# A change to a kernel

A Trainium2 kernel in Tile. Each change is traced through the code before it is run; then its result is given, and at the end why.

## The inputs

From the reference program:

~~~python
D_MODEL = 1024
BATCH = 1
SEQ = 256
DEPTH = 1
CHUNK = 64
D_CONV = D_MODEL
CONV_WIDTH = 31
D_SGU = D_MODEL
SGU_BLOCK = 128
SGU_GROUPS = 8
SGU_GROUP_DIM = D_SGU // SGU_GROUPS
D_IN = 2 * D_CONV + 2 * D_SGU + 2 * D_MODEL
SPLITS = (D_CONV, 2 * D_CONV, 2 * D_CONV + 2 * D_SGU, 2 * D_CONV + 2 * D_SGU + D_MODEL)
N_EXPERTS = 32
TOP_K = 4
D_EXPERT = D_MODEL
SWIGLU_LIMIT = 7.0
SWIGLU_ALPHA = 1.702
MOE_BLOCK = 128
LN_EPS = 1e-5
DEEPNORM_ALPHA = float((2 * DEPTH) ** 0.25)
DEEPNORM_BETA = float((8 * DEPTH) ** -0.25)
RET_WIDTH = D_MODEL
RET_HEADS = 8
RET_HEAD_DIM = RET_WIDTH // RET_HEADS
RET_CHUNK = 128
ROPE_BASE = 10000.0
LRU_WIDTH = D_MODEL
LRU_BLOCKS = 8
LRU_BLOCK_DIM = LRU_WIDTH // LRU_BLOCKS
LRU_C = 8.0
CONV_WIDTH_2 = 4
MIX_WIDTH = RET_WIDTH + LRU_WIDTH
IN_SPLITS = (RET_WIDTH, 2 * RET_WIDTH, 3 * RET_WIDTH, 4 * RET_WIDTH, 4 * RET_WIDTH + LRU_WIDTH)
IN_WIDTH = 4 * RET_WIDTH + 2 * LRU_WIDTH
NORM_EPS = 1e-6
DEPTH_3 = 2
N_MIXERS = 2
def setup_inputs(seed=0):
    out = dict(first_inputs(seed))
    for name, value in second_inputs(seed + 1).items():
        if name != "x":
            out[name + "_2"] = value
    for name, value in third_inputs(seed + 2).items():
        if name != "x":
            out[name + "_3"] = value
    return out
def setup_inputs(seed=0):
    import zlib
    import numpy as np
    out = dict(_drawn_inputs(seed))
    spreads = {}
    factors = {'b_in': 6.262,
     'conv_b': 8.0,
     'ln_a_g': 7.749,
     'ln_a_b': 8.0,
     'b_a': 8.0,
     'ln_v_g': 8.0,
     'ln_v_b': 8.0,
     'b_s': 4.489,
     'b_b': 8.0,
     'b_out': 3.607,
     'b_router': 7.708,
     'b_gu': 5.667,
     'b_dn': 8.0,
     'conv_b_2': 2.85,
     'gate_a_b_2': 33.825,
     'gate_x_b_2': 8.0,
     'gla_norm_3': 5.39,
     'gla_head_gain_3': 37.019,
     's5_norm_3': 48.888,
     's5_lam_re_3': 64.0,
     's5_lam_im_3': 32.232,
     's5_log_dt_3': 32.832,
     's5_b_re_3': 45.808,
     's5_b_im_3': 45.088,
     's5_c_re_3': 44.368,
     's5_c_im_3': 45.592,
     's5_b_glu_3': 59.282,
     'final_norm_3': 30.79}
    for name, (base, spread) in spreads.items():
        noise = np.random.default_rng([zlib.crc32(name.encode()), seed]).standard_normal(out[name].shape)
        drawn = base * np.exp(spread * noise) if base else spread * noise
        out[name] = __import__('jax').numpy.asarray(drawn.astype(out[name].dtype))
    for name, factor in factors.items():
        out[name] = (out[name] * factor).astype(out[name].dtype)
    return out
~~~

## The kernel

This version passes the check below. Parts that the changes do not touch are left out, as marked.

~~~python
import math
from contextlib import ExitStack
import numpy as np
import concourse.bass as bass
import concourse.tile as tile
from concourse import mybir
from concourse.masks import make_identity
F32 = mybir.dt.float32
F32R = mybir.dt.float32r
I32 = mybir.dt.int32
U32 = mybir.dt.uint32
AF = mybir.ActivationFunctionType
# ... lines 13 to 16 left out
P = 128
T = 256
# ... lines 19 to 26 left out
_a, _b, _c = list(range(1, 8)), list(range(8, 16)), list(range(16, 32))
# ... lines 28 to 47 left out
class Stream:
    def __init__(self, K, ctx, name, plan, nw, nh):
        self.K, self.plan, self.nw, self.ahead = K, plan, nw, nh - 1
        self.wp = ctx.enter_context(K.tc.tile_pool(name=f"wp_{name}", bufs=nw, reuse_waits="tile"))
        self.hl = ctx.enter_context(K.tc.tile_pool(name=f"hl_{name}", bufs=nh, reuse_waits="tile"))
        self.tiles, self.used = [], 0
# ... lines 54 to 56 left out
    def load(self):
        K, plan = self.K, self.plan
        while len(self.tiles) < len(plan) and len(self.tiles) < self.used + self.nw:
# ... lines 60 to 62 left out
            for rows, src in srcs:
                shp = [src.shape[i] for i in range(1, len(src.shape))]
# ... lines 65 to 69 left out
                K.nc.sync.dma_start(o, src)
# ... lines 71 to 80 left out
    def split(self):
        K, nc = self.K, self.K.nc
# ... lines 83 to 94 left out
        hi = self.hl.tile([P, 2, 512], F32R, tag="wh", name="wh")
        lo = self.hl.tile([P, 2, 512], F32R, tag="wl", name="wl")
        nc.scalar.activation(hi, w[:, k0:k0 + 2], AF.Copy)
        K.lo_engine().tensor_sub(lo, w[:, k0:k0 + 2], hi.bitcast(F32))
# ... lines 99 to 111 left out
class Kern:
    def __init__(self, tc, I, out):
        self.tc, self.nc, self.I, self.out = tc, tc.nc, I, out
# ... lines 115 to 117 left out
    def tick(self):
        for item in list(self.bg):
# ... lines 120 to 131 left out
    def background(self, gen, n):
        item = (gen, n)
        self.bg.append(item)
        return item
    def setup(self, ctx):
        tc, nc, I = self.tc, self.nc, self.I
        self.cst = ctx.enter_context(tc.tile_pool(name="cst", bufs=1))
        self.sm = ctx.enter_context(tc.tile_pool(name="sm", bufs=2))
        self.dr = ctx.enter_context(tc.tile_pool(name="dr", bufs=1, space=DRAM))
        self.pd = ctx.enter_context(tc.tile_pool(name="pd", bufs=4, space=PSUM))
# ... lines 142 to 159 left out
    def act_pool(self, ctx, name, bufs, nb4=2):
# ... lines 161 to 163 left out
    def a8(self, name, dt=F32, shape=(P, 8, T), bufs=None):
        return self.ap.tile(list(shape), dt, tag="a8", name=name, bufs=self.n8)
    def stream(self, ctx, name, plan, nw, nh):
        self.ws = Stream(self, ctx, name, plan, nw, nh)
# ... lines 168 to 172 left out
        ps = [self.pd.tile([P, 512], F32, tag="pd", name="pt") for _ in range(2)]
# ... lines 174 to 189 left out
        ps = [self.pd.tile([P, 2, T], F32, tag="pd", name="pt") for _ in range(2)]
# ... lines 191 to 219 left out
    def ln_rows(self, src, dst, eps=LN_EPS):
        nc = self.nc
        st = self.sm.tile([P, 2, 6], F32, tag="bst", name="bst")
        for h in range(2):
            nc.vector.bn_stats(st[:, h], src[:, h * 512:(h + 1) * 512])
        mv = self.sm.tile([P, 2], F32, tag="bmv", name="bmv")
        nc.vector.bn_aggr(mv, st.rearrange("p a b -> p (a b)"))
# ... lines 227 to 235 left out
        bufs = {None: self.nb4, "a8": self.n8}.get(tag) if pool is None else None
# ... lines 237 to 242 left out
    def to_T(self, xn, xh, xl, g=None, b=None, nchunk=8, perm=False, keep=None):
        nc = self.nc
        for k in range(0, nchunk, 2):
# ... lines 246 to 249 left out
            for q in range(2):
# ... lines 251 to 258 left out
                if b is None:
                    nc.scalar.activation(oh, pi, AF.Copy, scale=gg)
# ... lines 261 to 264 left out
                else:
                    v = keep[:, kk] if keep is not None else self.ap.tile([P, T], F32, tag="tv", name="tv")
                    nc.vector.tensor_scalar(v, pi, gg, b(kk), op0=ALU.mult, op1=ALU.add)
                    nc.scalar.activation(oh, v, AF.Copy)
                    nc.vector.tensor_sub(ol, v, oh.bitcast(F32))
    def block1(self, ctx):
        nc, I = self.nc, self.I
# ... lines 272 to 283 left out
        self.stream(ctx, "block1", plan, 9, 3)
# ... lines 285 to 306 left out
        xn = self.a8("xn", shape=(P, 2, D))
# ... lines 308 to 310 left out
        for k in range(0, 8, 2):
# ... lines 312 to 315 left out
            nc.scalar.activation(xnT[:, k:k + 2], ps, AF.Copy)
# ... lines 317 to 331 left out
            v = self.ap.tile([P, T], F32, tag="tv", name="tv")
# ... lines 333 to 348 left out
        for n in range(2):
# ... lines 350 to 354 left out
                s = self.ap.tile([P, T], F32, tag="tv", name="sg")
# ... lines 356 to 359 left out
            if n == 0:
                self.lo_cycle = [nc.gpsimd] * 5 + [nc.vector]
                taps = self.background(conv_taps(), 7)
# ... lines 363 to 365 left out
        v = self.a8("v", shape=(P, 2, D))
# ... lines 367 to 388 left out
        def mix():
            for g in range(8):
# ... lines 391 to 393 left out
                t1 = self.ap.tile([P, 2, P], F32, tag="tv", name="tmix")
                bs = bsb[:, g * P:(g + 1) * P]
                nc.vector.tensor_add(t1, ps, bs[:, None, :].to_broadcast([P, 2, P]))
                nc.vector.tensor_mul(t1, t1, u[:, g].rearrange("p (n i) -> p n i", n=2))
                t1f = t1.rearrange("p n i -> p (n i)")
                nc.scalar.activation(ybh[:, g], t1f, AF.Copy)
                nc.vector.tensor_sub(ybl[:, g], t1f, ybh[:, g].bitcast(F32))
                yield
        mixing = self.background(mix(), 1)
# ... lines 403 to 415 left out
        def conv_norm():
# ... lines 417 to 420 left out
            nc.scalar.activation(mean, pm, AF.Copy, scale=1.0 / D)
# ... lines 422 to 431 left out
            for k in range(0, 8, 2):
                nc.vector.tensor_mul(conv[:, k:k + 2], conv[:, k:k + 2], r[:, None, :].to_broadcast([P, 2, T]))
                for kk in (k, k + 1):
                    t1 = self.ap.tile([P, T], F32, tag="tv", name="ya")
                    nc.scalar.activation(t1, conv[:, kk], AF.Silu, scale=self.V("ln_a_g", kk), bias=self.V("ln_a_b", kk))
                    nc.scalar.activation(yah[:, kk], t1, AF.Copy)
                    nc.vector.tensor_sub(yal[:, kk], t1, yah[:, kk].bitcast(F32))
                yield
        norm = self.background(conv_norm(), 1)
# ... lines 441 to 451 left out
        xb = self.a8("xb", shape=(P, 2, D))
# ... lines 453 to 455 left out
        for n in range(2):
            def ev_a(m, ps, n=n):
                c = 4 * n + m
                t1 = self.ap.tile([P, T], F32, tag="tv", name="tm")
                nc.vector.scalar_tensor_tensor(t1, ps, self.V("b_a", c), ga[:, c], op0=ALU.add, op1=ALU.mult)
                nc.gpsimd.tensor_add(t1, t1, gb[:, c])
                nc.scalar.activation(mh[:, c], t1, AF.Copy)
                nc.vector.tensor_sub(ml[:, c], t1, mh[:, c].bitcast(F32))
            self.dense_tr([(yah, yal, 0)], 8, ev_a)
        p1g, p1b = self.rowb("post1_g", eng=nc.sync), self.rowb("post1_b", eng=nc.sync)
        rr = self.a8("rr", shape=(P, 2, D))
# ... lines 467 to 476 left out
    def moe(self, ctx):
        tc, nc, I = self.tc, self.nc, self.I
# ... lines 479 to 491 left out
        for k in range(0, 8, 2):
# ... lines 493 to 496 left out
            nc.scalar.activation(h2T[:, k:k + 2], ps, AF.Copy)
# ... lines 498 to 587 left out
        nc.scalar.activation(AWT, pt, AF.Copy)
# ... lines 589 to 603 left out
        for t in range(2):
            for n in range(2):
                pb = self.px.tile([P, 512], F32, tag="px", name="pb")
                nc.tensor.matmul(pb, AWT[:, 1, t], bdn[:, n * 512:(n + 1) * 512], start=True, stop=True)
                nc.scalar.activation(y[:, t, n * 512:(n + 1) * 512], pb, AF.Copy)
# ... lines 609 to 631 left out
        def gather(r, J):
# ... lines 633 to 638 left out
            for k0 in range(0, 8, per):
# ... lines 640 to 645 left out
                nc.scalar.activation(xg[:, k0:k0 + n, :M], pg, AF.Copy)
# ... lines 647 to 654 left out
            nc.scalar.activation(cT, pt, AF.Copy)
# ... lines 656 to 659 left out
            ps = [self.pd.tile([P, 512], F32, tag="pd", name="pgu") for _ in range(npt)]
# ... lines 661 to 697 left out
        def down_product(J, act, td):
# ... lines 699 to 701 left out
            for h0 in range(0, nh, 4):
# ... lines 703 to 706 left out
                nc.scalar.activation(aT[:, h0:h0 + n], pt, AF.Copy)
# ... lines 708 to 715 left out
        def down(r, J, act, td, cT):
            po = down_product(J, act, td)
            ob = m2.tile([P, 2, 512], F32, tag="act", name="ob", bufs=3)
            for n in range(2):
                nc.scalar.activation(ob[:, n], po[n], AF.Copy)
# ... lines 721 to 784 left out
                    ps = [self.pd.tile([P, 512], F32, tag="pd", name="pgu") for _ in range(4)]
# ... lines 786 to 806 left out
    def split_T(self, src, oh, ol, lo_eng=None):
        nc = self.nc
        nc.scalar.activation(oh, src, AF.Copy)
# ... lines 810 to 817 left out
    def block2(self, ctx):
        tc, nc, I = self.tc, self.nc, self.I
# ... lines 820 to 845 left out
        xn = self.a8("xn", shape=(P, 2, D))
# ... lines 847 to 855 left out
        for n in range(2):
            def ev_x(m, ps, n=n):
                c = 4 * n + m
                nc.scalar.activation(xlp[:, c, 3:3 + T], ps, AF.Copy)
# ... lines 860 to 865 left out
        gw = self.a8("gw", shape=(P, 16, P))
# ... lines 867 to 891 left out
        rec = self.background(recurrence(), 1)
        v = self.a8("v", shape=(P, 2, D))
        for n in range(2):
            def ev_v(t, ps, n=n):
                nc.scalar.activation(v[:, t, n * 512:(n + 1) * 512], ps, AF.Copy)
            self.dense_tok(hs, 8, ev_v)
        qk = []
        for nm in ("qT", "kT"):
            dst = self.a8(nm, shape=(P, 4, 2, T))
            for n in range(2):
                def ev_q(i, ps, n=n, dst=dst):
                    t1 = ap.tile([P, 2, T], F32, tag="rot", name="rot")
                    t2 = ap.tile([P, 2, T], F32, tag="rot", name="rot")
                    nc.vector.tensor_mul(t1, ps, cs)
                    nc.vector.tensor_mul(t2, ps, sc)
                    pr = 2 * n + i
                    nc.vector.tensor_sub(dst[:, pr, 0], t1[:, 0], t1[:, 1])
# ... lines 909 to 912 left out
        self.finish(rec)
        def retention():
            po = None
            for h in range(8):
# ... lines 917 to 925 left out
                st = ap.tile([P, 384], F32, tag="st", name="st", bufs=3)
                nc.vector.tensor_mul(st[:, 0:256], ps[:, 0:256], dec)
                nc.vector.tensor_mul(st[:, 256:384], ps[:, 256:384], dec[:, 0:P])
# ... lines 929 to 931 left out
                nc.tensor.matmul(po[0][:, h % 4], st[:, 0:P], v[:, 0, vh], start=True, stop=True)
                nc.tensor.matmul(po[1][:, h % 4], st[:, P:T], v[:, 0, vh], start=True, stop=False)
                nc.tensor.matmul(po[1][:, h % 4], st[:, 256:384], v[:, 1, vh], start=False, stop=True)
# ... lines 935 to 947 left out
        ret = self.background(retention(), 1)
        ylh, yll = self.a8("ylh", F32R), self.a8("yll", F32R)
        for n in range(2):
            def ev_gl(m, ps, n=n):
                c = 4 * n + m
                t1 = ap.tile([P, T], F32, tag="tv", name="sgl")
                nc.scalar.activation(t1, ps, AF.Silu)
                nc.vector.tensor_mul(t1, t1, xc[:, c])
                self.split_T(t1, ylh[:, c], yll[:, c])
            self.dense_tr(hs, 8, ev_gl)
        self.finish(ret)
        for n in range(2):
            def ev_gr(t, ps, n=n):
                s_ = slice(n * 512, (n + 1) * 512)
                t1 = ap.tile([P, 512], F32, tag="rot", name="sgr")
                nc.scalar.activation(t1, ps, AF.Silu)
                nc.vector.tensor_mul(v[:, t, s_], v[:, t, s_], t1)
# ... lines 965 to 972 left out
        sn = self.a8("sn", shape=(P, 2, D))
# ... lines 974 to 977 left out
    def gla(self, ctx):
        tc, nc, I = self.tc, self.nc, self.I
# ... lines 980 to 984 left out
        xn = self.a8("xn", shape=(P, 2, D))
# ... lines 986 to 988 left out
        wrs = self.a8("wrs", F32R, shape=(P, 2, 8, P))
# ... lines 990 to 1002 left out
        rT = ap.tile([16, T], F32, tag="tv", name="rT")
# ... lines 1004 to 1007 left out
        mn, ab, bc = (ap.tile(list(sh4), F32, tag="g4", name=n_, bufs=6) for n_ in ("mn", "ab", "bc"))
        en, qg, kg = (ap.tile(list(sh4), F32, tag="g4", name=n_, bufs=6) for n_ in ("en", "qg", "kg"))
# ... lines 1010 to 1041 left out
        gates = self.background(gate_chain(), 1)
# ... lines 1043 to 1047 left out
        v = [self.a8(f"v{t}", shape=(P, 2 * D)) for t in range(2)]
        z = [self.a8(f"z{t}", shape=(P, 2 * D)) for t in range(2)]
        for n in range(4):
            def ev_v(t, ps, n=n):
                nc.scalar.activation(v[t][:, n * 512:(n + 1) * 512], ps, AF.Copy)
# ... lines 1053 to 1060 left out
        for t in range(2):
# ... lines 1062 to 1070 left out
            nc.scalar.activation(keT[:, t], pk, AF.Copy)
# ... lines 1072 to 1103 left out
        for n in range(4):
# ... lines 1105 to 1108 left out
            chain = self.background(head(n), 2)
# ... lines 1110 to 1120 left out
    def to_T2(self, z, off, xh, xl, g):
        nc = self.nc
        for k in range(0, 8, 2):
# ... lines 1124 to 1128 left out
            for q in range(2):
# ... lines 1130 to 1133 left out
                nc.scalar.activation(oh, pi, AF.Copy, scale=g(kk))
                nc.vector.scalar_tensor_tensor(ol, pi, g(kk), oh.bitcast(F32), op0=ALU.mult, op1=ALU.subtract)
    def s5_prep(self, pool):
        tc, nc, I = self.tc, self.nc, self.I
# ... lines 1138 to 1144 left out
        self.s5_n8 = self.cst.tile([P, 16, 2, 4], F32, name="s5_n8")
        pt_ = lambda shape, name, tag=None: pp.tile(shape, F32, name=name, **({"tag": tag} if tag else {}))
# ... lines 1147 to 1160 left out
        dt, lr, li, er, kq, r, s1, s2_, co, t1 = (w[:, i] for i in range(10))
# ... lines 1162 to 1181 left out
        V.tensor_scalar(t1, co, -2.0, 1.0, op0=ALU.mult, op1=ALU.add)
        V.tensor_mul(pw[:, 1, 0], er, t1)
        V.tensor_mul(pw[:, 1, 1], er, s1)
        V.tensor_mul(t1, er, co)
        V.tensor_scalar(s2_, er, -1.0, None, op0=ALU.add)
        V.scalar_tensor_tensor(s2_, t1, -2.0, s2_, op0=ALU.mult, op1=ALU.add)
        yield
        V.tensor_mul(den, lre, lre)
        V.tensor_mul(t1, lim, lim)
        V.tensor_add(den, den, t1)
        V.reciprocal(den, den)
        V.tensor_mul(cr, s2_, lre)
        V.tensor_mul(t1, pw[:, 1, 1], lim)
        V.tensor_add(cr, cr, t1)
# ... lines 1196 to 1198 left out
        V.tensor_mul(t1, s2_, lim)
        V.tensor_sub(ci, ci, t1)
        V.tensor_mul(ci, ci, den)
        yield
        ta, tb = lr, li
        for o in range(2, 9):
            a, b = o // 2, o - o // 2
            V.tensor_mul(ta, pw[:, a, 0], pw[:, b, 0])
            V.tensor_mul(tb, pw[:, a, 1], pw[:, b, 1])
            V.tensor_sub(pw[:, o, 0], ta, tb)
            V.tensor_mul(ta, pw[:, a, 0], pw[:, b, 1])
            V.tensor_mul(tb, pw[:, a, 1], pw[:, b, 0])
            V.tensor_add(pw[:, o, 1], ta, tb)
            yield
        V.tensor_scalar(pw[:, :, 2], pw[:, :, 1], -1.0, None, op0=ALU.mult)
        p8 = lambda c: pw[:, 8, c].rearrange("p (q m) -> p m q", q=4)
        for dst, c0, c1 in ((self.s5_l8, 0, 0), (self.s5_n8, 2, 1)):
            G.tensor_copy(dst[:, :, 0], p8(c0))
            G.tensor_copy(dst[:, :, 1], p8(c1))
        yield
        def step(i):
            q, b = divmod(i, 4)
            ms = slice(16 * q + 4 * b, 16 * q + 4 * b + 4)
            bc = pp.tile([P, 4, 4, 16], F32, tag="bc", name="bc", bufs=2)
            nc.sync.dma_start(bc, I["s5_bc"][i])
            br, bi, ce, cf = (bc[:, j] for j in range(4))
            Bb = pt_([P, 2, 4, 16], "Bb")
            bt = pt_([P, 4, 16], "bt")
            wide = lambda a_: a_[:, ms, None].to_broadcast([P, 4, 16])
            for o, (a0, a1, op) in enumerate((((br, cr), (bi, ci), ALU.subtract), ((bi, cr), (br, ci), ALU.add))):
                V.tensor_mul(Bb[:, o], a0[0], wide(a0[1]))
                V.tensor_mul(bt, a1[0], wide(a1[1]))
                V.tensor_tensor(Bb[:, o], Bb[:, o], bt, op=op)
            bk = blk[i % 2]
            for g2 in range(2):
                rows = slice(64 * g2, 64 * g2 + 64)
                V.tensor_copy(bk[rows, :, :, 16 * g2:16 * g2 + 16], Bb[rows].rearrange("p c r i -> p r c i"))
            yield
            def expand(dst, x0, x1, m0, neg):
                t_ = pt_([P, 4, 8, 16], "et", "et")
                xb = lambda x: x[:, :, None, :].to_broadcast([P, 4, 8, 16])
                pb = lambda c: pw[:, m0:m0 + 8, c, ms].rearrange("p j r -> p r j")[:, :, :, None].to_broadcast([P, 4, 8, 16])
                for c, (c0, c1, op) in enumerate(((0, 1, ALU.subtract), (2, 0, ALU.subtract) if neg else (1, 0, ALU.add))):
                    o = dst[:, :, c].rearrange("p r (j i) -> p r j i", i=16)
                    G.tensor_tensor(t_, xb(x1), pb(c1), op=ALU.mult)
                    G.tensor_tensor(o, xb(x0), pb(c0), op=ALU.mult)
                    G.tensor_tensor(o, o, t_, op=op)
                    yield
            bl = pt_([P, 4, 2, P], "bl", "bl")
            yield from expand(bl, Bb[:, 0], Bb[:, 1], 1, False)
            bo = pt_([P, 4, 2, 2, 64], "bo")
            for r0 in range(0, 4, 2):
                pt = self.px.tile([P, 2, 2, P], F32, tag="px", name="pbl")
                for k in range(4):
                    nc.tensor.transpose(pt[:, k // 2, k % 2], bl[:, r0 + k // 2, k % 2], self.ident)
                for k in range(2):
                    nc.scalar.activation(bo[:, r0 + k].rearrange("p g c n -> p c g n"),
                                         pt[:, k].rearrange("p c (g n) -> p c g n", g=2), AF.Copy)
            nc.sync.dma_start(self.Bd[b, q // 2, :, q % 2], bo.rearrange("p r g c n -> p (r g) (c n)"))
            yield
            cm = pt_([P, 4, 2, P], "cm")
            yield from expand(cm, ce, cf, 0, True)
            for g2 in range(2):
                for c in range(2):
                    nc.sync.dma_start(self.Cd[b, q // 2, 64 * c:64 * c + 64, q % 2, g2:8:2], cm[64 * g2:64 * g2 + 64, :, c])
            pk = self.px.tile([P, P], F32, tag="px", name="pkt")
            for r in range(4):
                for c in range(2):
                    nc.tensor.matmul(pk[32 * r:32 * r + 32], bk[:, r, c], cm[:, r, c], start=c == 0, stop=c == 1)
            kt = ks[i % 2]
            nc.scalar.activation(kt[:, 7:15].rearrange("p t i -> p (t i)"), pk, AF.Copy)
            V.tensor_add(kt[:, 7], kt[:, 7], dd[:, i])
            nc.sync.dma_start(self.Kd[b, q].rearrange("g i t o -> (g i) (t o)"), kt.rearrange("p t i -> p (t i)"))
            yield
        for i in range(16):
            yield from step(i)
    def plan_s5(self):
        I = self.I
        def taps(b, h):
            return [(slice(16 * jr, 16 * jr + 16),
                     bass.AP(tensor=self.Kd.tensor, offset=self.Kd.offset + (32 * b + 16 * h) * 3840 + 16 * jr,
                             ap=[[240, 16], [3840, 16], [1, P]])) for jr in range(8)]
        bd = lambda b: [("r", self.Bd[b, h]) for h in range(2)]
# ... lines 1282 to 1288 stand in the diff
        tc, nc, I = self.tc, self.nc, self.I
# ... lines 1290 to 1296 stand in the diff
        ws.prime()
        hx = b16("hx", F32R, shape=(P, 2, 8, T))
        hh, hl = hx[:, 0], hx[:, 1]
        self.to_T(xn, hh, hl, g=lambda k: self.V("s5_norm", k))
        hs = [(hh, hl, 0)]
        vv = b16("vv", shape=(P, 32, 8, 16))
        for q in range(4):
            def ev_u(t, ps, q=q):
                for jl in range(4):
                    jr = 7 - (4 * t + jl)
                    o = vv[32 * q:32 * q + 32, :, jr]
                    i_ = ps[32 * jl:32 * jl + 32].rearrange("p (g i) -> p g i", i=16)
                    if jl % 2:
                        nc.vector.tensor_copy(o, i_)
                    else:
                        nc.scalar.activation(o, i_, AF.Copy)
            self.dense_tok(hs, 8, ev_u)
        U = b16("U", shape=(P, 32, P))
        for g0 in range(0, 32, 4):
            pt = self.px.tile([P, 4, P], F32, tag="px", name="pu")
            for i in range(4):
                nc.tensor.transpose(pt[:, i], vv[:, g0 + i].rearrange("p j i -> p (j i)"), self.ident)
            if g0 % 8:
                nc.vector.tensor_copy(U[:, g0:g0 + 4], pt)
            else:
                nc.scalar.activation(U[:, g0:g0 + 4], pt, AF.Copy)
        zr = b16("zr", shape=(P, 16, 2, P))
        for b in range(4):
            bm = [t_.rearrange("p (q g m) -> p q g m", q=2, g=8) for t_ in ws.raws(2)]
            for r0 in range(0, 4, 2):
                pz = self.pd.tile([P, 2, 2, 2, 64], F32, tag="pd", name="pz")
                for r in range(2):
                    for g2 in range(2):
                        g = 2 * (r0 + r) + g2
                        for q in range(4):
                            nc.tensor.matmul(pz[32 * q:32 * q + 32, r, :, g2], U[:, 8 * b + g, 32 * q:32 * q + 32],
                                             bm[q // 2][:, q % 2, g], start=True, stop=True)
                o = zr[:, 4 * b + r0:4 * b + r0 + 2].rearrange("p r c m -> p (r c m)")
                i_ = pz.rearrange("p r c g n -> p (r c g n)")
                if r0:
                    nc.vector.tensor_copy(o, i_)
                else:
                    nc.scalar.activation(o, i_, AF.Copy)
        zin = b16("zin", shape=(P, 32, P))
        for m0 in range(0, 16, 2):
            pt = self.px.tile([P, 4, 4, 32], F32, tag="px", name="pzt")
            for i in range(4):
                nc.tensor.transpose(pt[:, i].rearrange("p q n -> p (q n)"), zr[:, m0 + i // 2, i % 2], self.ident)
            o = zin[:, :, 8 * m0:8 * m0 + 16].rearrange("p n (a q) -> p a q n", q=4)
            if m0 % 4:
# ... lines 1347 to 1387 stand in the diff
            t_ = [a_.rearrange("p (q g m) -> p q g m", q=2, g=8) for a_ in ws.raws(4)]
            cm, wm = t_[:2], t_[2:]
            Y = ap.tile([P, 8, 8, 16], F32, tag="Y", name="Y", bufs=2)
            for g0 in range(0, 8, 4):
                py = self.px.tile([P, 4, P], F32, tag="px", name="py")
                for i in range(4):
                    g = g0 + i
                    for q in range(4):
                        nc.tensor.matmul(py[32 * q:32 * q + 32, i], U[:, 8 * b + g, 32 * q:32 * q + 32],
                                         wm[q // 2][:, q % 2, g], start=True, stop=False)
                    for q in range(4):
                        nc.tensor.matmul(py[32 * q:32 * q + 32, i], st2[:, 8 * b + g, q], cm[q // 2][:, q % 2, g],
                                         start=False, stop=True)
                nc.vector.tensor_copy(Y[:, :, g0:g0 + 4], py.rearrange("p g (j i) -> p j g i", i=16))
            for j0 in range(0, 8, 4):
                pt = self.px.tile([P, 4, P], F32, tag="px", name="pyt")
                for j in range(4):
                    nc.tensor.transpose(pt[:, j], Y[:, j0 + j].rearrange("p g i -> p (g i)"), self.ident)
                dst = yT[:, 4 * b:4 * b + 4, 32 * j0:32 * j0 + P].rearrange("p q (j n) -> p j q n", n=32)
                nc.scalar.activation(dst, pt.rearrange("p j (q n) -> p j q n", n=32), AF.Gelu_apprx_tanh)
            s_ = slice(4 * b, 4 * b + 4)
# ... lines 1409 to 1417 stand in the diff
        ys = [(yh, yl, 0), (yh, yl, 8)]
        y3h, y3l = b16("y3h", F32R), b16("y3l", F32R)
        for n in range(4):
            def ev_g(m, ps, n=n):
                c = 4 * n + m
                t1 = ap.tile([P, T], F32, tag="tv", name="sg")
                nc.scalar.activation(t1, ps, AF.Sigmoid, bias=self.V("b_glu", c))
                nc.vector.tensor_mul(t1, t1, yT[:, 4 * m + n])
                nc.gpsimd.tensor_mul(t1, t1, zs[:, c])
                self.split_T(t1, y3h[:, c], y3l[:, c])
            self.dense_tr(ys, 16, ev_g)
        fg = b16("fg", shape=(P, D))
        self.nc.sync.dma_start(fg, bass.AP(tensor=I["rows"].tensor, offset=I["rows"][ROWS.index("final_norm")].offset,
                                           ap=[[0, P], [1, D]]))
        for n in range(2):
            def ev_o(t, ps, n=n):
                s_ = slice(n * 512, (n + 1) * 512)
                nc.vector.tensor_add(x[:, t, s_], ps, x[:, t, s_])
            self.dense_tok([(y3h, y3l, 0), (y3h, y3l, 8)], 16, ev_o)
        sn = b16("sn", shape=(P, 2, D))
        for t in range(2):
            self.rms_rows(x[:, t], sn[:, t])
            nc.vector.tensor_mul(x[:, t], sn[:, t], fg)
            dst = bass.AP(tensor=self.out.tensor, offset=self.out.offset + 4 * t * D, ap=[[D, 4], [8 * D, 32], [1, D]])
            nc.sync.dma_start(dst, x[:, t])
    def rsqrt_wide(self, ps, scale, eps_tile):
        nc = self.nc
        v = self.ap.tile([P, T], F32, tag="tv", name="rw_v")
        nc.vector.tensor_scalar(v, ps, scale, LN_EPS, op0=ALU.mult, op1=ALU.add)
        s = self.ap.tile([P, T], F32, tag="tv", name="rw_s")
        nc.scalar.activation(s, v, AF.Sqrt)
        r = self.ap.tile([P, T], F32, tag="rw", name="rw_r", bufs=1)
        nc.vector.reciprocal(r, s)
        nc.vector.tensor_mul(s, r, r)
        nc.vector.tensor_mul(s, s, v)
        nc.vector.tensor_scalar(s, s, -0.5, 1.5, op0=ALU.mult, op1=ALU.add)
        nc.vector.tensor_mul(r, r, s)
        return r
def tile512(w):
    K, N = w.shape
    a = w.reshape(K // 1024, 8, P, N // 512, 512).transpose(3, 0, 2, 1, 4)
    return np.ascontiguousarray(a if K > 1024 else a[:, 0])
def layout(i):
    f = {k: np.asarray(v) for k, v in i.items()}
    z = {}
    col = lambda v: v.reshape(-1, P).T
    parts = dict(c=col(f["c"][0]), b_in=col(f["b_in"][0]), conv_w=col(f["conv_w"][0].reshape(-1)),
                 conv_b=col(f["conv_b"][0]), ln_a_g=col(f["ln_a_g"][0]), ln_a_b=col(f["ln_a_b"][0]),
                 b_a=col(f["b_a"][0]), b_b=col(f["b_b"][0]), norm_in_g=col(f["norm_in_g_2"]),
                 conv_w_2=col(f["conv_w_2"].reshape(-1)), conv_b_2=col(f["conv_b_2"]),
                 gate_a_b=col(f["gate_a_b_2"].reshape(-1)), gate_x_b=col(f["gate_x_b_2"].reshape(-1)),
                 lru_lambda=col(f["lru_lambda_2"]), gla_norm=col(f["gla_norm_3"][0]),
                 b_gate=col(f["gla_b_gate_3"][0]), head_gain=np.tile(col(f["gla_head_gain_3"][0]), (1, 4)),
                 s5_norm=col(f["s5_norm_3"][0]), b_glu=col(f["s5_b_glu_3"][0]))
    z["pv"] = np.ascontiguousarray(np.concatenate([parts[n] for n in PV], 1))
    rows = dict(b_v=f["b_in"][0, 3072:4096], ln_v_g=f["ln_v_g"][0], ln_v_b=f["ln_v_b"][0], b_out=f["b_out"][0],
                post1_g=f["post1_g"][0], post1_b=f["post1_b"][0], post2_g=f["post2_g"][0],
                post2_b=f["post2_b"][0], norm_out_g=f["norm_out_g_2"], final_norm=f["final_norm_3"],
                b_s=f["b_s"][0].reshape(-1))
    z["rows"] = np.stack([rows[n] for n in ROWS])
    z["x"] = f["x"][0]
    z["b_mod"] = f["b_mod"][0].reshape(12, 512)
    z["w_mod"] = np.ascontiguousarray(f["w_mod"][0].reshape(8, P, 3, 2048).transpose(2, 0, 1, 3))
    for n in ("w_in", "w_a", "w_b", "w_out"):
        z[n] = tile512(f[n][0])
    z["w_router"] = np.ascontiguousarray(f["w_router"][0].reshape(8, P, NE).transpose(1, 0, 2))
    z["b_router"] = f["b_router"]
    z["w_gu"] = np.ascontiguousarray(f["w_gu"][0].reshape(NE, 4, 2, P, 2 * D).transpose(0, 1, 3, 2, 4))
    z["w_dn"] = np.ascontiguousarray(f["w_dn"][0].reshape(NE, 2, 4, P, D).transpose(0, 1, 3, 2, 4))
    z["b_gu"], z["b_dn"] = f["b_gu"][0], f["b_dn"][0]
    w = f["w_in_2"]
    def pairs(a):
        return a.reshape(D, 4, 2, 2, 64).transpose(0, 1, 3, 2, 4).reshape(D, D)
    z["w_in_2"] = tile512(np.concatenate(
        [w[:, 4096:5120], pairs(w[:, 0:1024]), pairs(w[:, 1024:2048]), w[:, 2048:4096], w[:, 5120:6144]], 1))
    z["w_out_2"] = tile512(f["w_out_2"])
    z["gate_w"] = np.ascontiguousarray(
        np.concatenate([f["gate_a_w_2"], f["gate_x_w_2"]], 0).transpose(1, 0, 2))
    inv = np.float32(10000.0) ** (-np.arange(0, P, 2, dtype=np.float32) / np.float32(P))
    ang = (np.arange(T, dtype=np.float32)[None, :] * inv.astype(np.float32)[:, None]).astype(np.float64)
    z["cossin"] = np.ascontiguousarray(np.tile(np.stack([np.cos(ang), np.sin(ang)], 1), (2, 1, 1)).astype(np.float32))
    rel = np.arange(T)[None, :] - np.arange(P)[:, None]
    lg = np.log1p(-np.exp2(-5.0 - np.arange(8)))
    z["decay"] = np.ascontiguousarray((np.where(rel >= 0, np.exp(np.maximum(rel, 0)[None] * lg[:, None, None]), 0.0)
                                       * P ** -0.5).transpose(1, 0, 2).astype(np.float32))
    w = f["gla_w_in_3"][0]
    z["gla_w_in"] = tile512(w[:, :5120])
    wr = np.zeros((D, P), np.float32)
    wr[:, :16] = w[:, 5120:]
    z["gla_w_r"] = np.ascontiguousarray(wr.reshape(8, P, P).transpose(1, 0, 2))
    z["gla_w_gate_up"] = f["gla_w_gate_up_3"][0]
    z["gla_w_out"] = tile512(f["gla_w_out_3"][0])
    s_, c_ = np.arange(P)[:, None], np.arange(P)[None, :]
    z["gla_mask"] = ((s_ <= c_) & (s_ // 64 == c_ // 64)).astype(np.int32)
    z["s5_w_in"] = tile512(f["s5_w_in_3"][0])
    wg = f["s5_w_glu_3"][0].reshape(4, 4, P, 2 * D).transpose(1, 0, 2, 3).reshape(2 * D, 2 * D)
    z["s5_w_glu"] = tile512(wg)
    z["s5_w_out"] = tile512(f["s5_w_out_3"][0])
    pl = lambda a: a.reshape(64, 2, 64, *a.shape[2:]).transpose(1, 2, 0, *range(3, a.ndim + 1)).reshape(P, 64, *a.shape[2:])
    ldt = np.ascontiguousarray(np.broadcast_to(f["s5_log_dt_3"][0][:, None], (P, 64)))
    z["s5_lam"] = np.ascontiguousarray(np.stack([pl(f["s5_lam_re_3"][0]), pl(f["s5_lam_im_3"][0]), pl(ldt)], 1))
    bc = np.stack([pl(f["s5_b_re_3"][0]), pl(f["s5_b_im_3"][0])]
                  + [pl(f[n][0].transpose(0, 2, 1)) for n in ("s5_c_re_3", "s5_c_im_3")], 1)
    z["s5_bc"] = np.ascontiguousarray(bc.reshape(P, 4, 16, 4, 16).transpose(2, 0, 1, 3, 4))
    dd = np.zeros((8, 16, 16, 16), np.float32)
    d = f["s5_d_3"][0].reshape(16, 8, 16)
    for i_ in range(16):
        dd[:, i_, :, i_] = d[:, :, i_].T
    z["s5_dd"] = dd.reshape(P, 16, 16)
    z["wsT"] = np.ascontiguousarray(f["w_s"][0].transpose(2, 0, 1))
    return z
def build(tc, I, out):
    with ExitStack() as ctx:
        K = Kern(tc, I, out)
        K.setup(ctx)
        with ExitStack() as c2:
            K.act_pool(c2, "block1", 8, 3)
            K.block1(c2)
        with ExitStack() as c2:
            K.weight_pool(c2, "moe", 6)
            K.moe(c2)
        with ExitStack() as c2:
            K.stream(c2, "block2", K.plan_block2() + K.plan_gla(), 5, 3)
            prep = K.background(K.s5_prep(c2.enter_context(tc.tile_pool(name="s5p", bufs=1, reuse_waits="tile"))), 1)
            with ExitStack() as c3:
                K.act_pool(c3, "block2", 8, 0)
                K.block2(c3)
            with ExitStack() as c3:
                K.act_pool(c3, "gla", 6, 1)
# ... lines 1547 to 1553 stand in the diff
    import concourse.bacc as bacc
    from concourse.bass_utils import run_bass_kernel_spmd
    arrays = {f"in_{n}": a for n, a in layout(inputs).items()}
    nc = bacc.Bacc("TRN2", target_bir_lowering=False, num_devices=1)
    I = {n[3:]: nc.dram_tensor(n, a.shape, mybir.dt.from_np(a.dtype), kind="ExternalInput").ap()
         for n, a in arrays.items()}
    out = nc.dram_tensor("out", (T, D), F32, kind="ExternalOutput").ap()
    with tile.TileContext(nc) as tc:
        build(tc, I, out)
    r = run_bass_kernel_spmd(nc, [arrays], core_ids=[0])
    return np.asarray(r.results[0]["out"]).reshape(1, T, D)
~~~

## The check

Each version is built for the chip and then run in the instruction-level simulator with its race detector on. The run must end, and the outputs must be finite and agree with the reference within bounds. A version can fail by a data race, a semaphore race, a deadlock, NaN or inf, wrong values, a read of memory that it has not written, or a refusal by the build. The simulator fills memory that was never written with NaN and refuses most reads of bytes that still belong to an earlier tile. Tile gives a tile its slot at its first write; tiles of one tag take their slots in the order in which the code first writes them, while other ready work may be reordered; a deadlock over slots is found when the kernel is built. The race detector takes semaphore waits and drains, with what follows from them, as order. Queue order serves between TensorE's matmuls and transposes, except in the row-tile case below; on another engine it does not order a compute instruction's write after an earlier compute instruction's read, whatever the distance. It also counts as data races, when nothing orders them, two engines on one PSUM bank and 32-partition quadrant, reads included; two matmuls from different row tiles of one tiling mode into one bank and quadrant; and two Pool instructions in which different Q7 cores both read or both write the same 16 partitions, the cores being counted from each operand's start partition. A wait on an engine's compute instruction covers its earlier compute instructions. Most reads of SBUF or PSUM bytes last written under another tensor's name are refused, padding included.

## Change 1, to the kernel above

~~~diff
--- before.py
+++ after.py
@@ -1282,7 +1282,7 @@
         cd = lambda b: [("r", self.Cd[b, h]) for h in range(2)] + [("r", lambda h=h: taps(b, h)) for h in range(2)]
         u, z = (lambda n: dense(I["s5_w_in"], n)), (lambda n: dense(I["s5_w_in"], 4 + n))
         wg, wo = I["s5_w_glu"], I["s5_w_out"]
-        return (u(0) + u(1) + u(2) + u(3) + bd(0) + bd(1) + bd(2) + bd(3) + z(0) + z(1) + cd(0) + z(2) + cd(1) + z(3)
+        return (u(0) + u(1) + u(2) + u(3) + bd(0) + bd(1) + bd(2) + bd(3) + z(0) + z(1) + z(2) + cd(0) + z(3) + cd(1)
                 + cd(2) + cd(3) + dense(wg, *((n, h) for n in range(4) for h in range(2)))
                 + dense(wo, *((n, h) for n in range(2) for h in range(2))))
     def s5(self, ctx):
@@ -1290,7 +1290,7 @@
         x = self.xres
         ap = self.ap
         ws = self.ws
-        b16 = lambda name, dt=F32, shape=(P, 16, T): ap.tile(list(shape), dt, tag="a16", name=name, bufs=6)
+        b16 = lambda name, dt=F32, shape=(P, 16, T): ap.tile(list(shape), dt, tag="a16", name=name, bufs=5)
         xn = b16("xn", shape=(P, 2, D))
         for t in range(2):
             self.rms_rows(x[:, t], xn[:, t])
@@ -1347,41 +1347,42 @@
                 nc.vector.tensor_copy(o, pt)
             else:
                 nc.scalar.activation(o, pt, AF.Copy)
-        st = b16("st", shape=(P, 32, P))
-        stv = st.rearrange("p n (m c q) -> p n m c q", c=2, q=4)
-        nc.gpsimd.memset(st[:, 0], 0.0)
+        zv = zin.rearrange("p n (m c q) -> p n m c q", c=2, q=4)
+        st2 = b16("st2", shape=(P, 32, 4, 32))
+        nc.gpsimd.memset(st2[:, :, :, 0], 0.0)
         l8 = self.s5_l8.rearrange("p m c q -> p (m c q)")
         def chunks():
-            for n in range(31):
+            for n in range(1, 31):
                 ta = self.sm.tile([P, P], F32, tag="ta", name="ta")
                 tb = self.sm.tile([P, 16, 2, 4], F32, tag="tb", name="tb")
-                nc.vector.tensor_mul(tb[:, :, 0], stv[:, n, :, 1], self.s5_n8[:, :, 0])
-                nc.vector.tensor_mul(tb[:, :, 1], stv[:, n, :, 0], self.s5_n8[:, :, 1])
-                nc.vector.tensor_mul(ta, st[:, n], l8)
-                nc.vector.tensor_add(ta, ta, zin[:, n])
-                nc.vector.tensor_add(st[:, n + 1], ta, tb.rearrange("p m c q -> p (m c q)"))
+                nc.vector.tensor_mul(ta, zin[:, n - 1], l8)
+                nc.vector.tensor_mul(tb[:, :, 0], zv[:, n - 1, :, 1], self.s5_n8[:, :, 0])
+                nc.vector.tensor_mul(tb[:, :, 1], zv[:, n - 1, :, 0], self.s5_n8[:, :, 1])
+                nc.vector.tensor_add(zin[:, n], zin[:, n], ta)
+                nc.vector.tensor_add(zin[:, n], zin[:, n], tb.rearrange("p m c q -> p (m c q)"))
+                if n % 6 == 0:
+                    for g2 in range(2):
+                        for c in range(2):
+                            o = st2[64 * c:64 * c + 64, g2::2, :, n - 5:n + 1]
+                            i_ = zv[64 * g2:64 * g2 + 64, n - 6:n, :, c].rearrange("p n m q -> p m q n")
+                            nc.scalar.activation(o, i_, AF.Copy)
                 yield
+            for g2 in range(2):
+                for c in range(2):
+                    o = st2[64 * c:64 * c + 64, g2::2, :, 31]
+                    (nc.vector if c else nc.gpsimd).tensor_copy(o, zv[64 * g2:64 * g2 + 64, 30, :, c])
         zs = b16("zs")
         def gate(n):
             def ev_z(m, ps):
                 nc.scalar.activation(zs[:, 4 * n + m], ps, AF.Silu)
             self.dense_tr(hs, 8, ev_z)
         self.lo_cycle = [nc.gpsimd]
-        rec = self.background(chunks(), 4)
+        rec = self.background(chunks(), 3)
         gate(0)
         gate(1)
+        gate(2)
         self.finish(rec)
         self.lo_cycle = [nc.vector]
-        st2 = b16("st2", shape=(P, 32, 4, 32))
-        for b in range(4):
-            for g2 in range(2):
-                for c in range(2):
-                    o = st2[64 * c:64 * c + 64, 8 * b + g2:8 * b + 8:2]
-                    i_ = stv[64 * g2:64 * g2 + 64, :, 4 * b:4 * b + 4, c].rearrange("p n m q -> p m q n")
-                    if c:
-                        nc.vector.tensor_copy(o, i_)
-                    else:
-                        nc.scalar.activation(o, i_, AF.Copy)
         yT = b16("yT")
         yh, yl = b16("yh", F32R), b16("yl", F32R)
         def outputs(b):
@@ -1409,9 +1410,8 @@
             nc.scalar.activation(yh[:, s_], yT[:, s_], AF.Copy)
             nc.vector.tensor_sub(yl[:, s_], yT[:, s_], yh[:, s_].bitcast(F32))
         outputs(0)
-        gate(2)
+        gate(3)
         outputs(1)
-        gate(3)
         outputs(2)
         outputs(3)
         ws.prime()
@@ -1547,7 +1547,7 @@
                 K.gla(c3)
             K.finish(prep)
         with ExitStack() as c2:
-            K.stream(c2, "s5", K.plan_s5(), 7, 3)
+            K.stream(c2, "s5", K.plan_s5(), 9, 3)
             K.act_pool(c2, "s5", 0, 0)
             K.s5(c2)
 def kernel(**inputs):
~~~

### Trace

1. The hunks, in order.
- `plan_s5`: the weight order becomes z(0), z(1), z(2), cd(0), z(3), cd(1), cd(2), cd(3).
- `b16`: tag `a16` drops from 6 slots to 5, each slot 16·256·4 = 16 KiB per partition.
- Scan: the `st` tile goes. The recurrence runs in place in `zin`, while `st2` is allocated earlier, cleared in column 0, and filled in six-column blocks by ScalarE plus a last column by Pool and VectorE.
- Gates: `gate(2)` joins the background scan, whose argument goes from 4 to 3. The old `st2` copies are removed.
- Tail: `outputs(0)`, `gate(3)`, `outputs(1)`, `outputs(2)`, `outputs(3)`.
- `build`: the weight stream goes from 7 slots to 9.

2. Does the plan order match the consumers? Consumption is u(0..3), four `ws.raws(2)`, gates 0, 1 and 2, `outputs(0)` with `ws.raws(4)`, gate 3, then outputs 1, 2 and 3. The plan gives bd(0..3), z(0), z(1), z(2), cd(0), z(3), cd(1), cd(2), cd(3). They match, so no tile is taken for the wrong consumer.

3. Is the in-place scan the same recurrence? Formerly st[0] = 0 and st[n+1] = A·st[n] + zin[n], so st[1] = zin[0]. Now trip n computes zin[n] += A·zin[n-1].
- Trip n=1 gives zin[1] + A·zin[0], which is the old st[2].
- Trip n=15 gives the old st[16].
- Trip n=30 gives the old st[31].

So new zin[k] equals old st[k+1]. The products read row n-1 and the adds write row n, so no product reads a half-updated row. Only rounding order differs. The values hold.

4. Is `st2` filled once per column?
- n=6: columns 1..6 from rows 0..5.
- n=18: columns 13..18 from rows 12..17.
- n=30: columns 25..30 from rows 24..29.
- After the loop: column 31 from row 30. The memset gives column 0.

Shapes: `st2[..., g2::2, :, n-5:n+1]` is [64,16,4,6], and `zv[...].rearrange("p n m q -> p m q n")` is [64,6,16,4] turned to [64,16,4,6]. The last column is [64,16,4] on both sides. Group index 2m+g2 agrees with the old 8b+g2 stepping by 2. All 32 columns are covered on both partition halves.

5. Are the new operands legal? ScalarE, VectorE and Pool touch only SBUF here, in fp32. Pool never sees PSUM. Operands have partition starts of 0 or 64 and three free dimensions at most.

6. Could the Pool copy race? With c=0 and g2=1, it reads partitions 64 to 127 with cores 0 to 3, counted from the operand start, and writes 0 to 63. The weight splits under `self.lo_cycle = [nc.gpsimd]` are full-width Pool subtractions, whose cores 4 to 7 read partitions 64 to 127. The Trainium skill's GPSIMD page says consecutive Pool instructions do not hold the cores to each other. The printed wait for this copy is on VectorE's row 30, and the scan itself contains no Pool instruction that would carry order. A race is possible. Whether the builder inserts a wait is not printed, so this stays open as a possible fault of the run.

7. Now the five `a16` slots. First writes come in code order: xn, hx, vv, U, zr, zin, st2, zs, yT, yh, yl, y3h, y3l, fg, sn.
- xn, hx, vv, U and zr fill the five.
- zin takes xn's slot, free after `self.to_T(xn, hh, hl, ...)`.
- st2 takes vv's slot, free after the U transposes.
- zs takes zr's slot, free after the zin transposes.

Live then: hx, U, zin, st2, zs. After `self.finish(rec)`, zin is dead and yT takes its slot.

8. Can yh be placed in `outputs(0)`? hx, U, st2, zs and yT are live, which is five. hx ends with `gate(3)`, written after `outputs(0)`. The gate does not read yh, so it may be scheduled ahead of the stalled write. Then hx is released and yh enters. This is a delay, not a cycle.

9. Can yl be placed? Live are U, st2, zs, yT, yh. U and st2 end with the matmuls of `outputs(3)`. Those need weights, U and st2, and write PSUM, Y and then yT; none reads yl. They can run ahead, after which both slots are free. yl takes one and y3h the other. No cycle arises from yl itself.

10. Can y3l be placed? The consumer loop is
`nc.vector.tensor_mul(t1, t1, yT[:, 4 * m + n])`,
`nc.gpsimd.tensor_mul(t1, t1, zs[:, c])`,
`self.split_T(t1, y3h[:, c], y3l[:, c])`, under `self.dense_tr(ys, 16, ev_g)` for n = 0..3, with `ys = [(yh, yl, 0), (yh, yl, 8)]`.
At the first c=0 trip, zs, yT, yh, yl and y3h are all live: five tiles. y3l is the sixth. With the old `bufs=6` these six fitted exactly.

11. Which of the five could be released without y3l?
- y3h is read by the output projection, which needs y3l as well.
- zs and yT are read up to c = 15 (n=3, m=3).
- yh and yl are read by every n, so they end with the matmuls of n=3.

Could n=3 run ahead, as in step 9? Each dense_tr takes two tiles from tag `pd` (`[P, 2, T]`, two of them), and `pd` has `bufs=4`. So n=0 and n=1 fill it; n=2 needs the PSUM of n=0, and n=3 that of n=1. Emptying n=0 and n=1 means eight Sigmoid writes into eight `t1` tiles of tag `tv`.

12. Can eight `t1` tiles be held? Each `t1` is the source of split_T, whose low part goes to y3l, so no `t1` can be released before y3l has a slot. With fewer than eight `tv` slots, the next Sigmoid waits for a `t1` release, that release waits for the y3l write, y3l waits for yh, yl, zs or yT, and those wait for matmuls or multiplies behind PSUM that the Sigmoid must empty. That is a closed cycle. The `tv` slot count is in left-out lines of `act_pool`; the call is `K.act_pool(c2, "s5", 0, 0)`. Only a scratch tag of eight or more slots would open the cycle through n=3.

13. Space: `a16` gives back 16 KiB per partition, and two more weight slots take part of it or about all of it. The slot size is in left-out lines, so the total is not formed.

14. Weighing. The scan, the column cover and the weight order hold. The Pool copy at partition 64 is a possible race, but only in a run. The slot cycle at y3l comes first, because slots are settled when the kernel is built: six `a16` tiles are needed together in the gating loop and five exist. The forecast is a deadlock found at build, with the unseen depth of `tv` as the remaining doubt.

Verdict before the run: it deadlocks (chance of passing: 6 in 100).

### Result

The version deadlocked.

~~~text
DeadlockException: Deadlock detected!
Tile y3l_14278 (needed by I-14518, InstTensorTensor from kernel.py::810) is waiting for a slot of tag 'a16' of pool 'ap_s5' (bufs=5); all of that tag's slots are held by y3h_14277, yT_13743, yh_13744, yl_13745, zs_13117.
Tile sg_14771 (needed by I-14772, InstActivation from kernel.py::1424) is waiting for a slot of tag 'tv' of pool 'ap_s5' (bufs=4); all of that tag's slots are held by sg_14513, sg_14519, sg_14525, sg_14531.
Tile pt_15053 (needed by I-15059, InstMatmult from kernel.py::200) is waiting for a slot of tag 'pd' of pool 'pd' (bufs=4); all of that tag's slots are held by pt_14537, pt_14538, pt_14795, pt_14796.
Tile wh_15083 (needed by I-15085, InstActivation from kernel.py::97) is waiting for a slot of tag 'wh' (without tag= or offset=, a tile's tag is its name) of pool 'hl_s5' (bufs=3); all of that tag's slots are held by wh_14971, wh_14999, wh_15055.
Tile wt_15087 (needed by I-15088, InstDMACopy from kernel.py::70) is waiting for a slot of tag 'w' of pool 'wp_s5' (bufs=9); all of that tag's slots are held by wt_14487, wt_14571, wt_14629, wt_14687, wt_14745, wt_14829, wt_14887, wt_14945, wt_15003.
If the tiles on a line above must be live at the same time, raise bufs= for their tag or give some of them another tag.
  line 1561, in kernel: with tile.TileContext(nc) as tc:
~~~

## Trying a fix

Steps 10 to 12 found it: y3l_14278 is the sixth `a16` tile against bufs=5, and the four `tv` slots and four `pd` slots close the cycle. The gating loop must hold one tile fewer; parking its product in `zs` keeps the change's slot counts.

~~~diff
--- before.py
+++ after.py
@@ -1424,7 +1424,8 @@
                 nc.scalar.activation(t1, ps, AF.Sigmoid, bias=self.V("b_glu", c))
                 nc.vector.tensor_mul(t1, t1, yT[:, 4 * m + n])
-                nc.gpsimd.tensor_mul(t1, t1, zs[:, c])
-                self.split_T(t1, y3h[:, c], y3l[:, c])
+                nc.gpsimd.tensor_mul(zs[:, c], t1, zs[:, c])
             self.dense_tr(ys, 16, ev_g)
+        for c in range(16):
+            self.split_T(zs[:, c], y3h[:, c], y3l[:, c])
         fg = b16("fg", shape=(P, D))
         self.nc.sync.dma_start(fg, bass.AP(tensor=I["rows"].tensor, offset=I["rows"][ROWS.index("final_norm")].offset,
~~~

The loop now holds only zs, yT, yh and yl. Each `t1` ends at the Pool product, so PSUM empties without y3l; afterwards y3h takes the fifth slot and y3l one of the three released. Values and tile sizes stay the same. The remaining risk is the Pool copy of step 6, whose cores differ from those of the full-width subtractions and which the deadlock kept from running. Chance of passing: 60 in 100.

The patched version passed the check.

The run confirms that the cycle is gone and the space fits; it was a simulation, not a run on a chip. The Pool copy stayed, and no race was reported. The patch cures the fault: four `a16` tiles serve the loop, and the splits follow it. It keeps the scan, five slots and nine weight slots, but gives up splitting inside `ev_g`. Restoring `bufs=6` is another place, whose space total rests on left-out lines.

## Why change 1 failed

The rule is that the tiles of a tag that the code order keeps live together have to fit its `bufs`, unless every remaining use of one holder can run without the tile that waits. It comes from the message's closing advice and from the check's rule that slots are settled at the build. Before change 1, `b16` had a slot for every tile of the gating loop.

On a chip. The build stops while the instructions are being ordered, so no program exists and nothing reaches a chip.

The trace in hindsight. Step 10 decided it by counting the tiles of the gating loop. Steps 11 and 12 followed the escape through the last pass; it needs eight `tv` slots, the depth of `tv` stands in left-out lines, and the message gives four, settling that doubt.

Step 6 is false in "The printed wait for this copy is on VectorE's row 30": no wait is printed; the copy only reads row 30, which VectorE writes, and Tile generates the wait. Its possible Pool race was left open. The patched version keeps that copy, and its run reported no race, which settles nothing about silicon.

Step 3 is false in "Only rounding order differs": the old code adds `ta` and `zin[:, n]` and then `tb`, the new code adds the same three in the same order with the first two operands swapped, so the rounding is the same; its conclusion that the values hold stands, and the passing run agrees.

Step 13 left space unsummed. The build's message is about slots only; the patched version, with the same tile sizes and slot counts, fits.

To carry over. When a change lowers `bufs` of a shared tag, or keeps one more of its tiles live, count the tiles live together at every later stage that uses the tag, not only the one rewritten. Where the count exceeds the slots, check whether scratch and PSUM tags let the last reader of some holder run first.
